# A change to a kernel

A Trainium2 kernel in Tile. Each change is traced through the code before it is run; then its result is given, and at the end why.

## The inputs

From the reference program:

~~~python
D_MODEL = 1024
BATCH = 1
SEQ = 1024
DEPTH = 2
N_MIXERS = 2
CONV_WIDTH = 3
HEAD_DIM = 64
N_Q_HEADS = D_MODEL // HEAD_DIM
N_KV_HEADS = 4
GROUP = N_Q_HEADS // N_KV_HEADS
WINDOW = 128
BLOCK = 128
D_FF = ((8 * D_MODEL // 3 + 255) // 256) * 256
QKV_WIDTH = (N_Q_HEADS + 2 * N_KV_HEADS) * HEAD_DIM
N_CONV_LAYERS = (DEPTH + 1) // 2
N_ATTN_LAYERS = DEPTH // 2
EPS = 1e-6
kernel_name = "hybrid_shortconv_swa_sink_alibi_swiglu"
_drawn_inputs = setup_inputs
def setup_inputs(seed: int = 0) -> dict:
    key = jax.random.key(seed)
    ks = jax.random.split(key, 14)
    f32 = jnp.float32
    d = D_MODEL
    def w(k, shape, fan_in):
        return jax.random.normal(k, shape, f32) * (fan_in ** -0.5)
    return {
        "x": jax.random.normal(ks[0], (BATCH, SEQ, d), f32),
        "conv_w_in": w(ks[1], (N_CONV_LAYERS, d, 3 * d), d),
        "conv_w": w(ks[2], (N_CONV_LAYERS, CONV_WIDTH, d), CONV_WIDTH),
        "conv_w_out": w(ks[3], (N_CONV_LAYERS, d, d), d),
        "attn_w_qkv": w(ks[4], (N_ATTN_LAYERS, d, QKV_WIDTH), d),
        "attn_q_gain": 1.0 + 0.05 * jax.random.normal(ks[5], (N_ATTN_LAYERS, HEAD_DIM), f32),
        "attn_k_gain": 1.0 + 0.05 * jax.random.normal(ks[6], (N_ATTN_LAYERS, HEAD_DIM), f32),
        "attn_sinks": 0.5 * jax.random.normal(ks[7], (N_ATTN_LAYERS, N_Q_HEADS), f32),
        "attn_w_o": w(ks[8], (N_ATTN_LAYERS, N_Q_HEADS * HEAD_DIM, d), N_Q_HEADS * HEAD_DIM),
        "norm_mixer": 1.0 + 0.05 * jax.random.normal(ks[9], (DEPTH, d), f32),
        "norm_ffn": 1.0 + 0.05 * jax.random.normal(ks[10], (DEPTH, d), f32),
        "ffn_w_gate_up": w(ks[11], (DEPTH, d, 2 * D_FF), d),
        "ffn_w_down": w(ks[12], (DEPTH, D_FF, d), D_FF),
    }
def setup_inputs(seed=0):
    import zlib
    import numpy as np
    out = dict(_drawn_inputs(seed))
    spreads = {}
    factors = {'attn_q_gain': 6.288, 'attn_k_gain': 6.275, 'attn_sinks': 200.0}
    for name, (base, spread) in spreads.items():
        noise = np.random.default_rng([zlib.crc32(name.encode()), seed]).standard_normal(out[name].shape)
        drawn = base * np.exp(spread * noise) if base else spread * noise
        out[name] = __import__('jax').numpy.asarray(drawn.astype(out[name].dtype))
    for name, factor in factors.items():
        out[name] = (out[name] * factor).astype(out[name].dtype)
    return out
~~~

## The kernel

This version passes the check below. Parts that the changes do not touch are left out, as marked.

~~~python
import heapq
from collections import deque
from contextlib import ExitStack
from types import SimpleNamespace
import concourse.bass as bass
import concourse.tile as tile
from concourse import mybir
from concourse._compat import with_exitstack
F32 = mybir.dt.float32
F32R = mybir.dt.float32r
AF = mybir.ActivationFunctionType
ALU = mybir.AluOpType
P = 128
D = 1024
T = 1024
NK = D // P
NB = T // P
HD = 64
NH = 16
DFF = 2816
NF = DFF // P
NCONV = 3
# ... lines 23 to 30 stand in the diff
C_SINK = C_CONV + NCONV * NK
C_QG = C_SINK + NK
C_KG = C_QG + 1
C_INVS = C_KG + 1
C_NEGS = C_INVS + NH
C_ONES = C_NEGS + NK
C_HALF = C_ONES + 1
C_ID = C_HALF + 2
C_DIST = C_ID + P
# ... lines 40 to 51 stand in the diff
KINDS = 7
SUMS = {2: 3, 3: 0, 5: 2, 6: 1}
GROUP = 4
HALF = T // 2
RING = 8
PAIRS = NF // 2
# ... lines 58 to 61 left out
def trunk_kernel(ctx: ExitStack, tc: tile.TileContext, xT, small, w_in, w_out, w_q, w_v, w_o, w_gu, w_dn, out):
# ... lines 63 to 67 left out
    def slot(tag, shape=(P, D), dtype=F32, bufs=1):
        uid[0] += 1
        return sb.tile(list(shape), dtype, tag=tag, name=f"{tag}_{uid[0]}", bufs=bufs)
    def pair_slot(tag):
        return slot(tag, (P, 2, D), F32R)
    def bank(tag):
        uid[0] += 1
        return pm.tile([P, 512], F32, tag=tag, name=f"{tag}_{uid[0]}", bufs=4 if tag == "acc" else 1)
    def plain(ap):
        return ap.bitcast(F32)
    class Weights:
        def __init__(self, tags=None):
            self.tags = tags
            self.raw = slot(tags[0]) if tags else slot("WR", bufs=2)
            self.hi = self.lo = None
        def alloc(self):
            if self.tags:
                self.hi, self.lo = (slot(t, dtype=F32R) for t in self.tags[1:])
                return
            self.hi = slot("WH", dtype=F32R, bufs=2)
            self.lo = slot("WL", dtype=F32R, bufs=2)
        def load(self, src, k0, n):
            c = slice(k0 * P, (k0 + n) * P)
            nc.sync.dma_start(self.raw[:, c].rearrange("p (k c) -> p k c", c=P), src)
        def load_pairs(self, src, k0, n):
            c = slice(k0 * P, (k0 + n) * P)
            p = slice(k0 // 2 * P, (k0 + n + 1) // 2 * P)
# ... lines 95 to 98 left out
        def split(self, k0, n, hi_eng, lo_eng):
            c = slice(k0 * P, (k0 + n) * P)
            if self.hi is None:
# ... lines 102 to 130 left out
    def product(ps, w, operands, n=None):
# ... lines 132 to 145 left out
        slot(tag, bufs=2)
# ... lines 147 to 150 left out
    X = [slot(f"X{k}") for k in range(NK)]
    ident = cst[:, C_ID : C_ID + P]
# ... lines 153 to 156 left out
    def finish_x(stage, m, first, hi_eng=act, ss_eng=pool, parts=1):
# ... lines 158 to 195 left out
        ps = bank("P3")
# ... lines 197 to 200 left out
    def token_r_rows():
        ss = state["ss"]
        one = slot("s0", (P, P), F32R)
        dve.memset(plain(one), 1.0)
        hi, lo = slot("G3", dtype=F32R), slot("G4", dtype=F32R)
# ... lines 206 to 225 left out
        ps = Acc()
# ... lines 227 to 231 left out
    def conv_layer(follow):
# ... lines 233 to 247 left out
        ps = bank("P3")
# ... lines 249 to 278 left out
        at = line.at
        line.end = -2 * 18 * MM
# ... lines 281 to 283 left out
        rows = [None, None]
# ... lines 285 to 300 left out
        for u in (0, 2):
            dst = [out_sums[i, u : u + 2][:, :, 0 : 4 * P] for i in range(4)]
            parts = [[w_out[2 * (u + i) + r][:, c] for i in (0, 1)] for r in (0, 1) for c in (0, 1)]
# ... lines 304 to 308 left out
        units, bank_at, ring_granule = tools.units, tools.bank_at, tools.ring_granule
# ... lines 310 to 336 left out
        def keep(name, ps, tag, t):
            it = {}
            def copy(i):
                if not it:
                    it["x"] = slot(tag)
                act.copy(it["x"][:, halves[i]], ps.half(i))
# ... lines 343 to 352 left out
        def part(p, odd, h):
            return lambda: X[2 * p + odd][:, halves[h]]
        def t2(p):
            def get():
                if p // 2 not in T2:
                    T2[p // 2] = slot("WL", (P, 2, HALF), bufs=2)
                return T2[p // 2][:, p % 2]
# ... lines 360 to 574 left out
        C_OF = {0: (0, 0), 1: (0, 0), 2: (0, 1), 3: (1, 1), 4: (1, 0), 5: (1, 1), 6: (0, 1)}
# ... lines 576 to 580 left out
        def out_product(u, k):
# ... lines 582 to 587 left out
            odd, h = C_OF[k]
            return get, 2 * u + odd, h
        def lead_in(done):
# ... lines 591 to 647 left out
            for k in range(1, KINDS):
                for u in range(GROUP):
                    get, m, h = out_product(u, k)
                    t = line.end
# ... lines 652 to 655 left out
                    else:
                        add_out(get, m, h, t + 0.05, ALU.subtract if k in (4, 6) else ALU.add)
                        done(h, m, t)
                if k == 4:
                    begin1 = line.end
            return begin1, line.end, s + 34.7
# ... lines 662 to 679 left out
                ("A2", "A3"),
                ("A4", "A5"),
            ),
        )
# ... lines 684 to 689 stand in the diff
    lo_half, hi_half = slice(0, HALF), slice(HALF, T)
    class Line:
        def __init__(self):
            self.end = 0.0
            self.parts = []
            self.heap = []
            self.n = 0
        def at(self, t, f, *args):
            self.n += 1
            heapq.heappush(self.heap, (t, self.n, f, args))
        def work(self, n, f, *args):
            self.parts.append((self.end, f, args))
            self.end += n * MM
# ... lines 703 to 706 left out
        def run(self):
            for t, f, args in self.parts:
# ... lines 709 to 711 left out
    def sums_of(a11, a12, a21, a22, s2, s3, s1, s4):
        return [
            lambda: dve.tensor_tensor(s3, a11, a21, ALU.subtract),
            lambda: dve.tensor_tensor(s2, a22, s3, ALU.subtract),
            lambda: dve.tensor_tensor(s4, a12, s2, ALU.subtract),
# ... lines 717 to 725 left out
    def added_sums(dst, parts, line, t, gap):
        def copy(i):
            if isinstance(parts[i], list):
                for j, part in enumerate(parts[i]):
                    nc.sync.dma_start(dst[i][j], part)
            else:
                nc.sync.dma_start(dst[i], parts[i])
        def add(to, of):
            nc.gpsimd.dma_start(dst[to], dst[of], accum_op=ALU.add)
        for i in range(4):
            line.at(t + 0.5 * gap * i, copy, i)
        for i, (to, of) in enumerate(((0, 2), (2, 3), (3, 0), (1, 3))):
            line.at(t + gap * (2.5 + i), add, to, of)
    def first_added_sums(layer, line, t, gap):
        tile_ = first_sums[layer]
        for u in (0, 2):
            dst = [tile_[i, u : u + 2][:, :, 0 : 4 * P] for i in range(4)]
            parts = [w_gu[layer, r * NF + u : r * NF + u + 2][:, :, c] for r, c in ((0, 0), (0, 1), (1, 0), (1, 1))]
# ... lines 744 to 749 left out
        raw = it["raw"]
# ... lines 751 to 760 left out
    def split_steps(out_hi, out_lo, raw, lo_eng=dve):
# ... lines 762 to 765 left out
    def split_steps_of_minus(out_hi, out_lo, raw, lo_eng=dve):
# ... lines 767 to 770 left out
    def scheme(line, ring_tags, before=None):
        at = line.at
        units = {}
        def rooms(tags):
# ... lines 775 to 805 left out
        def granule_work(it, n, ops_of, j, bank_of, start, stop):
            for e in range(n):
                def three(e=e):
# ... lines 809 to 814 left out
                    last = stop and e == n - 1
# ... lines 816 to 830 left out
            def get():
                if (u, name) not in units:
                    units[u, name] = bank(tag)
                return units[u, name]
            return get
        return SimpleNamespace(
            units=units,
            rooms=rooms,
# ... lines 839 to 861 left out
    def channel_mixer(layer, next_stage, src_of, operands, raw_tags, extra_tags, keep_tags, slots, begin_with=(), first_w=None, line=None, lead_in=None, before=None, follow=None):
        line = line or Line()
        at = line.at
# ... lines 865 to 870 left out
        units, rooms, ring, ring_room = tools.units, tools.rooms, tools.ring, tools.ring_room
# ... lines 872 to 906 left out
        def tail_part(h, m, ks):
# ... lines 908 to 911 left out
            for k in ks:
                def three(k=k):
                    hi, lo = w()
# ... lines 915 to 979 left out
            dve.scalar_tensor_tensor(X[m][:, c], X[m][:, c], g, units["rows", h], ALU.mult, ALU.mult)
# ... lines 981 to 1022 left out
        for odd in (0, 1):
# ... lines 1024 to 1218 left out
        def next_operand(m, h, t):
# ... lines 1220 to 1225 left out
            def lo():
# ... lines 1227 to 1230 left out
        def down_product(u, k, granules):
# ... lines 1232 to 1236 left out
            for g in granules:
                n = min(4, PAIRS - 4 * g)
                c = slice(4 * g * P, (4 * g + n) * P)
                last = 4 * g + n == PAIRS
# ... lines 1241 to 1287 left out
        for m in range(GROUP):
            dst = [down_sums[layer][m][i][:, 0 : PAIRS * P] for i in range(4)]
            parts = [w_dn[layer, 2 * m + r][:, c] for r in (0, 1) for c in (0, 1)]
            added_sums(dst, parts, line, steady_begins + 75.0 * m, 9.0)
        if layer == 0:
            first_added_sums(1, line, begin + 10.0, 18.0)
            for i, (u, n) in enumerate(((0, 2), (2, 2), (KEYS_AS_PAIR, 1))):
                dst = [q_sums[s, u : u + n][:, :, 0 : 4 * P] for s in range(4)]
                parts = [w_q[e, u : u + n][:, :, r] for e in (0, 1) for r in (0, 1)]
# ... lines 1297 to 1303 left out
        def load_hidden(k, i, t, t_split):
# ... lines 1305 to 1315 left out
            def lo():
# ... lines 1317 to 1351 left out
    def attention_layer():
        line = yield
        at = line.at
# ... lines 1355 to 1396 left out
        def operand_sums(p, tags, t):
            s = {}
            even, odd = 2 * p, 2 * p + 1
# ... lines 1400 to 1403 left out
                    s["tiles"] = [slot(tag, (P, 2, 2, HALF), F32R) for tag in tags]
# ... lines 1405 to 1425 left out
            def lo(i):
                dve.tensor_tensor(s["t"][i][:, 1], s["raw"][i], plain(s["t"][i][:, 0]), ALU.subtract)
            def store_one(i):
                nc.gpsimd.dma_start(q_ops[p, i], plain(s["t"][i]).rearrange("p j c -> p (j c)"))
            def store(i):
                dst = q_ops[p, 2 * i : 2 * i + 2].rearrange("k p c -> p k c")
                nc.gpsimd.dma_start(dst, plain(s["tiles"][i]).rearrange("p k j c -> p k (j c)"))
            at(t, first)
            for n, i in enumerate((0, 2, 1, 3)):
                at(t + 0.7 + 0.7 * n, sum_, i)
                at(t + 1.45 + 0.7 * n, hi, i)
                at(t + 3.5 + 0.7 * n, lo, i)
            for i in (0, 1) if len(tags) == 2 else range(4):
                at(t + 6.4, store if len(tags) == 2 else store_one, i)
        def project_v(q):
            ps = []
            for i in range(4):
                if i % 2 == 0:
                    pb = bank("acc")
                ps.append(pb[:, (i % 2) * 256 : (i % 2) * 256 + 256])
                t = slice((4 * q + i) * P, (4 * q + i + 1) * P)
                for k in range(NK):
                    wh, wl = it["wv"][k // 4]
                    c = slice((k % 4) * 256, (k % 4) * 256 + 256)
# ... lines 1450 to 1453 left out
        def keep_v(q, pair):
            if pair == 0:
                v.append(slot(f"A{4 + q}", (P, 4, NKV, 2, HD), F32R))
            two = []
            for i in (2 * pair, 2 * pair + 1):
                src = it["v", q][i].rearrange("p (g d) -> p g d", d=HD)
                rb = it["r"][:, 4 * q + i : 4 * q + i + 1]
                two.append((v[q][:, i, :, 0, :], v[q][:, i, :, 1, :], src, rb))
            for hi, lo, src, rb in two:
                act.activation(hi, src, AF.Copy, scale=rb)
            for hi, lo, src, rb in two:
                dve.scalar_tensor_tensor(lo, src, rb, plain(hi), ALU.mult, ALU.subtract)
        kz = {}
        def spread(eng, wide, y):
            copy = act.copy if eng is act else eng.tensor_copy
            copy(wide.rearrange("p (b h d) -> p b h d", b=4, h=2), y.unsqueeze(3).to_broadcast([P, 4, 2, HD]))
        def turn_blocks(pb, wide):
            for b in range(4):
                t = slice(b * P, (b + 1) * P)
                pe.transpose(pb[:, t], wide[:, t], ident)
        def scale_rows(raw, wide, q, pb):
            turn_blocks(pb, wide)
            c = slice(q * 512, q * 512 + 512)
            dve.tensor_tensor(raw[:, c], raw[:, c], pb, ALU.mult)
# ... lines 1478 to 1488 stand in the diff
                    it[name] = Weights()
                    nc.sync.dma_start(it[name].raw.rearrange("p (k c) -> p k c", k=n), src)
                at(t, f)
            def split_v(q):
                raw = it["wv", q].raw
                hi, lo = (slot(f"G{8 + 2 * i + q}", dtype=F32R) for i in (0, 1))
                dve.tensor_copy(hi, raw)
                dve.tensor_tensor(lo, raw, plain(hi), ALU.subtract)
                it.setdefault("wv", []).append((hi, lo))
# ... lines 1498 to 1503 stand in the diff
            operand_sums(0, ("A2", "A3"), t - 4.6)
            operand_sums(1, ("A0", "A1"), t + 1.5)
            operand_sums(2, ("A4", "A5"), t + 8.0)
            def mean():
                ps = bank("P3")
                for b in range(NB):
                    c = slice(b % 4 * P, (b % 4 + 1) * P)
                    pe.matmul(ps[:, b : b + 1], state["ss", b // 4][:, c], ones, start=True, stop=True)
                it["ps"] = ps
            def token_rows():
                m = slot("rs_m", (P, NB))
                it["r"], it["eps"] = slot("r", (P, NB)), slot("eps_r", (P, NB))
                dve.tensor_scalar(m, it["ps"][:, 0:NB], 1.0 / D, EPS, ALU.mult, ALU.add)
                dve.tensor_scalar(it["eps"], m, EPS, None, ALU.mult)
                rsqrt(it["r"], m, (P, NB))
            def part(g, e, i):
                if g not in kz:
                    kz[g] = pair_slot(f"A{g}"), pair_slot(f"A{g + 2}")
                hi, lo = kz[g]
                raw = key_raw[g]
                rows, rest = (slice(x * HD, (x + 1) * HD) for x in (e, 1 - e))
                if i == 0:
                    act.copy(hi[rows, e, :], raw[rows, :])
                elif i == 1:
                    dve.tensor_copy(hi[rest, e, :], raw[rows, :])
                elif i == 2:
                    eng = dve if (g, e) == (0, 0) else pool
                    eng.tensor_tensor(lo[rows, e, :], raw[rows, :], plain(hi[rows, e, :]), ALU.subtract)
                else:
                    act.copy(lo[rest, e, :], plain(lo[rows, e, :]))
            it["part"] = part
            def project_values(q):
                def f():
                    it["v", q] = project_v(q)
                line.work(51, f)
            project_values(0)
            line.work(4, mean)
            at(line.end + 0.05, token_rows)
            project_values(1)
            operand_sums(3, ("G8", "G10", "G9", "G11"), line.end + 0.1)
            first_pairs()
        Q = {}
        O = {}
        sums = {}
# ... lines 1548 to 1553 stand in the diff
        seq = [(KEYS_AS_PAIR, k) for k in KEY_ORDER] + [(u, k) for u in range(NK // 2) for k in QUERY_ORDER]
        n_first = 2 * KINDS
        rooms = {}
        even_raw = {}
        last_raw = {}
        def pair_rooms():
            wr = slot("WR", (P, 2, 4 * P), bufs=2)
            rooms["held"] = slot("WR", (P, 2, HALF), bufs=2)
            rooms["spare"] = slot("WH", (P, 2, HALF), F32R, bufs=2)
            rooms["odd"] = slot("WH", bufs=2)
            wl = [slot("WL", (P, 2, 4 * P), F32R, bufs=2) for _ in range(2)]
            g0 = slot("G0", (P, 2, 4 * P))
            rooms["raws"] = [x[:, i] for x in (wr, g0) for i in (0, 1)]
            rooms["grans"] = wl + [rooms["spare"], slot("G2", (P, 2, 4 * P), F32R)]
            rooms["banks"] = [bank(f"P{i}") for i in range(3)]
        def raw_room(j):
            return rooms["raws"][j % 4 if j < n_first else j % 2]
        def gran_room(j):
            return rooms["grans"][j % 4 if j < n_first - 1 else 2 if j == n_first - 1 else j % 2]
# ... lines 1573 to 1580 left out
        def split_granule(j, hi_eng=dve, lo_eng=pool):
            g, raw = gran_room(j), raw_room(j)
            act.copy(g[:, 0], raw) if hi_eng is act else hi_eng.tensor_copy(g[:, 0], raw)
            lo_eng.tensor_tensor(g[:, 1], raw, plain(g[:, 0]), ALU.subtract)
        def bank_of(u, k):
            four = rooms["banks"]
            return four[2] if k in (4, 5, 6) else four[(u + 1) % 2 if k != 1 else u % 2]
        def raw_of_even(u):
            name = "key" if u == KEYS_AS_PAIR else "query"
            if name not in even_raw:
                even_raw[name] = slot("G1" if u == KEYS_AS_PAIR else "G7")
                if u == KEYS_AS_PAIR:
                    key_raw[0] = even_raw[name]
            return even_raw[name]
# ... lines 1595 to 1601 stand in the diff
            if not last_raw:
                both = slot("XS7", (P, 2, D))
                last_raw[0] = both[:, 0], both[:, 1]
            return last_raw[0]
        def finish(u, k, soon):
            held = lambda i: rooms["held"][:, i]
            even = lambda h: raw_of_even(u)[:, halves_of[h]]
            odd = lambda h: raw_of_odd(u)[0][:, halves_of[h]]
            ps = lambda: bank_of(u, k)
            if k == 0:
                soon(lambda: act.copy(held(1), ps()))
            if k == 5:
                soon(lambda: act.activation(held(0), ps(), AF.Copy, scale=-1.0))
            if k == 2:
                soon(lambda: act.copy(even(1), ps()))
# ... lines 1617 to 1620 left out
            if k == 3:
                soon(lambda: act.activation(odd(0), ps(), AF.Copy, scale=-1.0))
                soon(lambda: dve.tensor_tensor(odd(1), held(0), ps(), ALU.subtract))
            if k == 4:
                soon(lambda: dve.tensor_tensor(odd(0), odd(0), ps(), ALU.subtract))
        def part_of_x(k, p):
            return xs[2 * p + (k != 0)][:, :, halves_of[k == 6]]
        def three(j, p, x):
            u, k = seq[j]
            ps, g = bank_of(u, k), gran_room(j)
            c = slice(p * P, (p + 1) * P)
            begin, end = k in (0, 1, 4, 5) and p == 0, p == NK // 2 - 1
            for i, (w, b) in enumerate(((0, 0), (0, 1), (1, 0))):
                pe.matmul(ps, g[:, w, c], x[:, b, :], start=begin and i == 0, stop=end and i == 2, skip_group_check=True)
                yield
        def first_pairs():
# ... lines 1637 to 1639 left out
            def squares(g, h):
                if h == 0:
                    s["side", g] = slot(f"G{5 + g}")
                c = halves_of[h]
                act.activation(s["side", g][:, c], key_raw[g][:, c], AF.Square)
            def stats(g):
                s["st", g] = bank("P3")
                head_stats(s["st", g], s["side", g], 0, NB)
# ... lines 1648 to 1654 left out
            def wide(g, q):
# ... lines 1656 to 1661 left out
                dve.scalar_tensor_tensor(raw, raw, qkg, s["rows"], ALU.mult, ALU.mult)
# ... lines 1663 to 1681 left out
            for j in range(n_first):
                begins[j] = line.end
                u, k = seq[j]
                for p in range(NK // 2):
# ... lines 1686 to 1692 left out
                    if (j, p) in ((11, 3), (12, 0), (12, 1), (12, 2)):
                        line.work(1, first.stats, {(11, 3): 4, (12, 0): 6, (12, 1): 0, (12, 2): 2}[j, p], 2)
                    if (j, p) == (12, 2):
                        for d, f in ((0.1, first.mean), (0.5, first.guess), (0.9, first.newton), (1.2, first.wide0), (2.9, first.wide1)):
                            at(line.end + d, f)
                    if p == 1 and j == 13:
                        line.work(2, first.rows0)
                t = line.end
# ... lines 1701 to 1709 left out
                if j == 9:
                    for i, d in enumerate((0.7, 0.06, 1.6, 3.1)):
                        at(t + d, it["part"], 0, 0, i)
# ... lines 1713 to 1733 left out
            pos["free"] = "P3"
            t = line.end
            at(t - 0.5, first.hi0)
            at(t - 0.5, first.hi1)
            at(t - 0.3, first.lo0)
            at(t - 0.3, first.lo1)
            for pair in (0, 1):
# ... lines 1741 to 1752 stand in the diff
                if "st" not in t:
                    t["st"] = bank(pos["free"])
                for b in range(b0, b0 + n, 2):
                    head_stats(t["st"], t["side"][b // 4][:, b % 4 * P : (b % 4 + 2) * P], b, 2)
# ... lines 1757 to 1763 left out
            def halves(e):
                rows = [slice(0, HD), slice(HD, P)]
                return rows[e], rows[1 - e]
            def raw_half(h, rows):
                return t["raw"][rows, h * 512 : h * 512 + 512].rearrange("p (s q) -> p s q", q=SUB)
# ... lines 1769 to 1775 stand in the diff
                q = Q[i][h]
                eng.tensor_tensor(q[rest, :, e, :], raw_half(h, rows), plain(q)[rows, :, e, :], ALU.subtract)
            rows_of = lambda h: scale_rows(t["raw"], t["side"][h], h, bank(pos["free"]))
            wide_of = lambda h: spread(pool, t["side"][h], t["y"][:, 4 * h : 4 * h + 4, :])
            if steps:
                shared = lambda h: spread(act, t["side"][h], t["y"][:, 4 * h : 4 * h + 4, :])
# ... lines 1782 to 1818 left out
            ):
                for f in fs:
                    plan(d + later, f)
        def key_blocks(b):
            return [1] if b == 0 else [0, 1]
        def sub_keys(b, sub):
            s = 2 * b + sub
            k0 = max(s - 2, 0) * SUB
# ... lines 1827 to 1833 stand in the diff
                kc = slice(k0, k0 + n)
                q = Q[i][b // 4][:, (2 * b + sub) % 8].rearrange("p e q -> p (e q)")
                pe.matmul(ps[:, sub, 0:n], q, hi[:, g, kc], start=True, stop=False)
                pe.matmul(ps[:, sub, 0:n], q, lo[:, g, kc], start=False, stop=True)
# ... lines 1838 to 1851 stand in the diff
                    u["ps"][:, sub, 0:n],
                    dist[:, KEYS - n :],
                    cst[:, C_NEGS + i : C_NEGS + i + 1],
                    sinks[:, i : i + 1],
# ... lines 1856 to 1859 left out
                u["live"].append(live)
                u["mx"].append(mx)
        def exponents(i, b):
            u = S[i, b]
            if i % 2 == 0 and b % 4 == 0:
                sums[i // 2, b // 4] = slot("den", (P, 8, 2), bufs=3)
            for sub in (0, 1):
                live = u["live"][sub]
# ... lines 1868 to 1914 stand in the diff
            act.copy(o, ps[0:HD])
            dve.tensor_tensor(o, ps[HD:P], o, ALU.add)
        def divide_steps(p, h, k):
            it = {}
            def sink():
                t = least[p, h]
                tiles = sinks[:, 2 * p : 2 * p + 2]
                pool.tensor_tensor(t, t, tiles.unsqueeze(1).to_broadcast([P, 8, 2]), ALU.subtract)
                act.activation(t, t, AF.Exp)
                pool.tensor_tensor(sums[p, h], sums[p, h], t, ALU.add)
            def wide():
# ... lines 1926 to 1928 left out
                it["wide"] = slot("s1", (P, HALF))
                spread(pool, it["wide"], d[:, 4 * k : 4 * k + 4, :])
            def rows():
                it["ps"] = bank(pos["free"])
                turn_blocks(it["ps"], it["wide"])
            def scale():
                c = slice(k * 2 * P, (k + 1) * 2 * P)
                o = O[p, h][:, :, c].rearrange("p e (s q) -> p s e q", q=SUB)
                dve.tensor_tensor(o, o, it["ps"].rearrange("p (s e q) -> p s e q", s=4, q=SUB), ALU.mult)
            return wide, rows, scale, sink
        due = {}
        divisions = {}
        for p in range(NK // 2):
            for h in (0, 1):
# ... lines 1943 to 1956 stand in the diff
        def plan(d, f):
            agenda.setdefault(pos["step"] + d, []).append(f)
        def planned_early():
            for f in agenda.pop(pos["step"] - 0.5, []):
                f()
        def planned():
            for f in agenda.pop(pos["step"], []):
                f()
            pos["step"] += 1
        def step(work, full=True):
# ... lines 1967 to 1972 stand in the diff
                pos["piece"] += 1
# ... lines 1974 to 1981 stand in the diff
                "H": lambda: at(2, turn_hi),
                "L": lambda: at(2, turn_lo),
                "P": piece,
                "k": planned_early,
                "K": planned,
            }
            for c in ORDER:
                calls[c]()
        o_split = {}
        def split_o(i, tag, d):
            o_split[i] = pair_slot(tag)
            for h in (0, 1):
                hi, lo = split_o_half(i, h, pool)
                plan(d + h, hi)
                plan(d + h + 0.5, lo)
        def split_o_half(i, h, lo_eng):
            hi, lo = (o_split[i][:, j, h * HALF : h * HALF + HALF] for j in (0, 1))
            raw = lambda: O[i // 2, h][:, i % 2, :]
            return (
                lambda: act.copy(hi, raw()),
                lambda: lo_eng.tensor_tensor(lo, raw(), plain(hi), ALU.subtract),
            )
        early = list(range(EARLY))
        late = list(range(EARLY, NK))
        def soon(f):
            plan(-0.5 if pos["piece"] == 0 else 0, f)
# ... lines 2008 to 2010 left out
        def room(n):
            if n >= 4 and n < 8:
                if n not in first_rooms:
                    first_rooms[n] = slot(("G8", "G10", "G11", "G9")[n - 4], (P, 2, HALF), F32R)
                return first_rooms[n]
            r = n if n < 4 else (n - 8) % 5
            return xs[2 * r][:, :, hi_half] if r < 4 else rooms["spare"]
        def load_operand(n):
            if n < len(loads):
                k, p = loads[n]
                src = q_ops[p, STREAMED.index(k)].rearrange("p (j c) -> p j c", c=HALF)
                nc.sync.dma_start(plain(room(n)), src)
# ... lines 2023 to 2029 left out
        def work_of_pairs():
            n = 0
            for j in range(n_first, len(seq)):
# ... lines 2033 to 2036 left out
                for p in range(NK // 2):
# ... lines 2038 to 2040 left out
                    for i in range(3):
                        next(steps)
                        n += 1
                        if i == 2 and streamed:
                            after_use(used["n"])
                            used["n"] += 1
# ... lines 2047 to 2056 stand in the diff
        yield
        E = mybir.EngineType
        with tc.manual_schedule(engines={E.PE, E.Activation, E.DVE, E.Pool, E.SP}):
            rooms["banks"] = [bank("acc") for _ in range(4)]
# ... lines 2061 to 2073 stand in the diff
            run(work)
            pos["values"] = None
            j = len(seq)
            w = SimpleNamespace(hi=gran_room(j)[:, 0], lo=gran_room(j)[:, 1])
            todo = [late[0], late[1]]
            free = ["XS4", "XS7"]
            first_w = {}
            for m in range(NK):
                acc = Acc()
                work = product(acc, w, o_split, len(early))
                for k in range(len(early)):
# ... lines 2085 to 2090 stand in the diff
                        for t, tag in ((NK - 2, "XS0"), (NK - 1, "XS2")):
                            o_split[t] = pair_slot(tag)
                            for i, f in enumerate(split_o_half(t, 0, dve)):
                                plan(0.5 + i, f)
                        both = slot("WR", (P, 2, len(late) * P), bufs=2)
                        for t, tag in enumerate(("WH", "WL")):
                            raw = both[:, t]
                            nc.sync.dma_start(raw.rearrange("p (k c) -> p k c", c=P), w_o[t][:, len(early) :, :])
# ... lines 2099 to 2111 stand in the diff
        begin_with = []
        for e in (0, 1):
            wide, rows, scale = divisions[NK // 2 - 1, 1, e]
            hi, lo = split_o_half(NK - 2 + e, 1, dve)
            begin_with += [(0.0 + 2.7 * e, wide), (2.6 + 2.5 * e, rows), (2.6 + 2.5 * e, scale), (6.5 + 1.2 * e, hi), (7.5 + 1.2 * e, lo)]
# ... lines 2117 to 2150 left out
def _small(inp):
    import numpy as np
    f = np.float32
    def cols(v):
        return v.reshape(-1, P).T
    c = np.zeros((P, C_END), f)
    gains = [inp["norm_mixer"][0], inp["norm_ffn"][0], inp["norm_mixer"][1], inp["norm_ffn"][1]]
    for s, g in enumerate(gains):
# ... lines 2159 to 2177 left out
    rows = np.arange(NH * HD).reshape(NH, HD)
# ... lines 2179 to 2194 left out
def kernel(**inputs):
# ... lines 2196 to 2200 left out
    args = [
        nc.dram_tensor(f"in_{n}", arrays[n].shape, mybir.dt.from_np(arrays[n].dtype), kind="ExternalInput").ap()
        for n in _NAMES
    ]
    args.append(nc.dram_tensor("out_0", (D, T), F32, kind="ExternalOutput").ap())
# ... lines 2206 to 2209 left out
~~~

## The check

Each version is built for the chip and then run in the instruction-level simulator with its race detector on. The run must end, and the outputs must be finite and agree with the reference within bounds. A version can fail by a data race, a semaphore race, a deadlock, NaN or inf, wrong values, a read of memory that it has not written, or a refusal by the build. The simulator fills memory that was never written with NaN and refuses most reads of bytes that still belong to an earlier tile. Tile gives a tile its slot at its first write; tiles of one tag take their slots in the order in which the code first writes them, while other ready work may be reordered; a deadlock over slots is found when the kernel is built. The race detector takes semaphore waits and drains, with what follows from them, as order. Queue order serves between TensorE's matmuls and transposes, except in the row-tile case below; on another engine it does not order a compute instruction's write after an earlier compute instruction's read, whatever the distance. It also counts as data races, when nothing orders them, two engines on one PSUM bank and 32-partition quadrant, reads included; two matmuls from different row tiles of one tiling mode into one bank and quadrant; and two Pool instructions in which different Q7 cores both read or both write the same 16 partitions, the cores being counted from each operand's start partition. A wait on an engine's compute instruction covers its earlier compute instructions. Most reads of SBUF or PSUM bytes last written under another tensor's name are refused, padding included.

## Change 1, to the kernel above

~~~diff
--- before.py
+++ after.py
@@ -23,8 +23,7 @@
 EPS = 1e-6
 MASKED = -1e30
 NKV = 4
-TILES = [0, 2, 1, 3, 4, 6, 5, 7]
-HEADS = [2 * i + e for i in TILES for e in range(2)]
+HEADS = list(range(NH))
 SLOPES = [2.0 ** (-8.0 * (h + 1) / NH) for h in HEADS]
 C_GAIN = 0
 C_CONV = C_GAIN + 4 * NK
@@ -40,12 +39,12 @@
 SUB = P // 2
 KEYS = 3 * SUB
 C_END = C_DIST + KEYS
-LAG = 4
+LAG = 6
 QUERY_ORDER = (0, 5, 2, 6, 1, 3, 4)
 KEY_ORDER = (0, 1, 5, 2, 6, 3, 4)
 KEYS_AS_PAIR = 4
 STREAMED = (5, 2, 3, 4)
-ORDER = "SPTMEDkPHLVOPK"
+ORDER = "SPTMEDkoPHLVOPK"
 EARLY = 4
 REST = 2
 WARM = 9
@@ -684,6 +683,7 @@
     q_sums = tc.dram_tile((4, GROUP + 1, P, 5 * P), F32, name="s4")
     q_ops = tc.dram_tile((4, 4, P, D), F32, name="q_ops")
     xres = [tc.dram_tile((P, T), F32, name=f"xres{m}") for m in range(NK)]
+    x_aside = {m: tc.dram_tile((P, T), F32, name=f"x_aside{m}") for m in range(NK - 3, NK)}
     first_sums = [tc.dram_tile((4, GROUP, P, 5 * P), F32, name=f"s1_{l}") for l in range(2)]
     down_sums = [[tc.dram_tile((4, P, (PAIRS + 1) * P), F32, name=f"s2_{l}_{u}") for u in range(GROUP)] for l in range(2)]
     hidden = [[tc.dram_tile((KINDS, 2, P, HALF), F32, name=f"h_{l}_{i}") for i in range(SLOTS)] for l in range(2)]
@@ -1478,11 +1478,14 @@
         s_bufs = []
         def score_buffers():
             g2 = slot("G2")
-            s_bufs.append(slot("s0", (P, 2, 2 * P)))
-            s_bufs.extend(g2[:, h * 512 : h * 512 + 512].rearrange("p (e c) -> p e c", e=2) for h in (0, 1))
+            s_bufs.append(slot("s0", (P, 2 * KEYS)))
+            s_bufs.extend(g2[:, h * 512 : h * 512 + 2 * KEYS] for h in (0, 1))
             for s in s_bufs:
-                pool.memset(s[:, 0, KEYS:], 0.0)
-                pool.memset(s[:, 1, 0:SUB], 0.0)
+                pool.memset(s[:, KEYS : KEYS + SUB], 0.0)
+        def last_x_back():
+            for m in x_aside:
+                X[m] = slot(f"X{m}")
+                nc.sync.dma_start(X[m], x_aside[m])
         def keys_and_values():
             def load(name, src, n, t):
                 def f():
@@ -1498,6 +1501,8 @@
             t = begin
             at(t - 150.0, act.preload_act_table_set, "natural_log_exp_and_others")
             at(t - 20.0, constants)
+            for m in x_aside:
+                at(t + 9.0 + 2.0 * (m - NK + 3), lambda m=m: nc.sync.dma_start(x_aside[m], X[m]))
             for q in (0, 1):
                 load(("wv", q), w_v[:, 4 * q : 4 * q + 4, :], 4, t + (-14.0, -12.5)[q])
                 at(t + (-9.3, -6.6)[q], split_v, q)
@@ -1548,6 +1553,7 @@
         least = {}
         S = {}
         PT = {}
+        parts = {}
         PV = {}
         key_raw = {}
         halves_of = (lo_half, hi_half)
@@ -1595,7 +1601,7 @@
         def raw_of_odd(u):
             if u == KEYS_AS_PAIR:
                 if 1 not in key_raw:
-                    key_raw[1] = slot("G4")
+                    key_raw[1] = slot("X6")
                 return key_raw[1], None
             if u + 1 < NK // 2:
                 return rooms["odd"], None
@@ -1741,12 +1747,15 @@
                 at(t + 0.1, keep_v, 1, pair)
             for d, f in ((0, first.rows1), (1, first.hi2), (1.5, first.hi3), (2, first.lo2), (3, first.lo3)):
                 agenda.setdefault(d, []).append(f)
+        def q_tag(i, h):
+            crossed = ("G5", "G4") if i // 2 % 2 == 0 else ("G4", "G5")
+            return ("G3", crossed[0])[h] if i % 2 == 0 else (crossed[1], "G6")[h]
         def keep_q(i, raw_of, side=None, later=0, steps=False):
             t = {}
             def squares(h):
                 if "raw" not in t:
                     t["raw"] = raw_of()
-                    wide = slot(f"G{5 + i % 2}") if side is None else side
+                    wide = slot("X5" if i % 2 else q_tag(i, 1)) if side is None else side
                     t["side"] = [wide[:, h * 512 : h * 512 + 512] for h in (0, 1)]
                 act.activation(t["side"][h], t["raw"][:, h * 512 : h * 512 + 512], AF.Square)
             def stats_of(b0=0, n=NB):
@@ -1769,7 +1778,7 @@
             def part_hi(h, e):
                 rows, _ = halves(e)
                 if e == 0:
-                    Q.setdefault(i, []).append(slot(f"G{(3, 5)[h] + i % 2}", (P, 8, 2, SUB), F32R))
+                    Q.setdefault(i, []).append(slot(q_tag(i, h), (P, 8, 2, SUB), F32R))
                 act.copy(Q[i][h][rows, :, e, :], raw_half(h, rows))
             def part_lo(h, e, eng=pool):
                 rows, rest = halves(e)
@@ -1827,7 +1836,7 @@
             return k0, (s + 1) * SUB - k0
         def scores(i, b):
             hi, lo = kz[i // 4]
-            g = i % 2
+            g = i // 2 % 2
             ps = bank("P0").rearrange("p (e c) -> p e c", e=2)
             for sub in (0, 1):
                 k0, n = sub_keys(b, sub)
@@ -1838,14 +1847,14 @@
             S[i, b] = {"ps": ps}
         def maxima(i, b):
             u = S[i, b]
-            s = s_bufs[(i * NB + b) % 3]
+            s = s_bufs[units.index((i, b)) % 3]
             if i % 2 == 0 and b % 4 == 0:
                 least[i // 2, b // 4] = slot("mx", (P, 8, 2), bufs=2)
             u["s"], u["live"], u["mx"] = s, [], []
             for sub in (0, 1):
                 _, n = sub_keys(b, sub)
-                end = (3 + sub) * SUB
-                live = s[:, sub, end - n : end]
+                end = (1 + sub) * KEYS
+                live = s[:, end - n : end]
                 mx = least[i // 2, b // 4][:, (2 * b + sub) % 8, i % 2 : i % 2 + 1]
                 dve.tensor_tensor_reduce(
                     live,
@@ -1868,47 +1877,50 @@
                 den = sums[i // 2, b // 4][:, (2 * b + sub) % 8, i % 2 : i % 2 + 1]
                 act.activation(live, live, AF.Exp, bias=u["mx"][sub], scale=-1.0, accum_out=den)
         def turn(i, b):
-            s = S.pop((i, b))["s"]
-            own, pos["free"] = ("P1", "P3") if b % 2 else ("P3", "P1")
-            ps = bank(own).rearrange("p (k e c) -> p k e c", k=2, e=2)
-            for kb in key_blocks(b):
-                for e in range(2):
-                    pe.transpose(ps[:, kb, e, :], s[:, e, kb * P : (kb + 1) * P], ident)
-            PT[i, b] = ps
+            u = S.pop((i, b))
+            own, pos["free"] = ("P1", "P3") if i % 2 else ("P3", "P1")
+            ps = bank(own)
+            for blk in range(b == 0, 3):
+                c = slice(blk * P, (blk + 1) * P)
+                pe.transpose(ps[:, c], u["s"][:, c], ident)
+            PT[i, b] = ps.rearrange("p (k c) -> p k c", c=P)
+        def part_tag(p, b, lo):
+            if b % 2 == 0:
+                return ("G0", "G8" if p == NK // 2 - 1 else "X7")[lo]
+            return ("G9" if p == NK // 2 - 1 else "X6", "G1")[lo]
         def turn_hi(i, b):
-            ps = PT[i, b]
-            both = slot(f"G{b % 2}", (P, 2, 2, 2, P), F32R)
-            f = key_blocks(b)[0]
-            act.copy(both[:, 0, f:], ps[:, f:])
-            PT[i, b] = (ps, both)
+            p, e = i // 2, i % 2
+            if e == 0:
+                parts[p, b] = [slot(part_tag(p, b, l), (P, 3, 2, P), F32R) for l in (0, 1)]
+            f = int(b == 0)
+            act.copy(parts[p, b][0][:, f:, e, :], PT[i, b][:, f:3])
         def turn_lo(i, b):
-            ps, both = PT[i, b]
-            f = key_blocks(b)[0]
-            dve.tensor_tensor(both[:, 1, f:], ps[:, f:], plain(both[:, 0, f:]), ALU.subtract)
-        def values(i, b):
-            both = PT.pop((i, b))[1]
-            th, tl = both[:, 0], both[:, 1]
-            kbs = key_blocks(b)
-            g = 2 * (i // 4) + i % 2
-            ps = pos["values"] if b % 2 and pos["values"] else bank("P2")
-            ps = ps[:, 0 : 2 * P].rearrange("p (e c) -> p e c", e=2)
-            for n, kb in enumerate(kbs):
-                blk = b - 1 + kb
-                first, last = n == 0, n == len(kbs) - 1
-                vb = v[blk // 4][:, blk % 4, g].rearrange("p l d -> p (l d)")
-                pe.matmul(ps, vb, th[:, kb], start=first, stop=False)
-                pe.matmul(ps, vb, tl[:, kb], start=False, stop=last)
-            p = i // 2
-            if b == 0 and i % 2 == 0:
+            p, e = i // 2, i % 2
+            f = int(b == 0)
+            hi, lo = parts[p, b]
+            dve.tensor_tensor(lo[:, f:, e, :], PT.pop((i, b))[:, f:3], plain(hi)[:, f:, e, :], ALU.subtract)
+        def values(p, b, sub):
+            if sub == 0:
+                ps = pos["values"] if b % 2 and pos["values"] else bank("P2")
+                PV[p, b] = ps.rearrange("p (s e c) -> p s e c", s=2, e=2)
+                terms = [(b - 1, 0, slice(0, P)), (b, 1, slice(0, SUB))]
+            else:
+                terms = [(b, 2, slice(0, P)), (b - 1, 1, slice(SUB, P))]
+            terms = [t for t in terms if t[0] >= 0]
+            ps = PV[p, b][:, sub]
+            todo = [(blk, k, rows, part) for blk, k, rows in terms for part in parts[p, b]]
+            for n, (blk, k, rows, part) in enumerate(todo):
+                vb = v[blk // 4][rows, blk % 4, p].rearrange("p l d -> p (l d)")
+                pe.matmul(ps, vb, part[rows, k], start=n == 0, stop=n == len(todo) - 1)
+            if b == 0 and sub == 0:
                 if p < 2:
                     for h in (0, 1):
                         O[p, h] = slot(f"G{8 + 2 * p + h}", (P, 2, HALF))
                 else:
                     both = slot(("A2", "XS6")[p - 2], (P, 2, 2, HALF))
                     O[p, 0], O[p, 1] = both[:, 0], both[:, 1]
-            PV[i, b] = ps
         def keep_o(i, b):
-            ps = PV.pop((i, b))
+            ps = PV[i // 2, b][:, :, i % 2]
             rows = slice((i % 2) * HD, (i % 2 + 1) * HD)
             o = O[i // 2, b // 4][rows, :, (b % 4) * P : (b % 4 + 1) * P].rearrange("p e (s q) -> p s e q", q=SUB)
             ps = ps.rearrange("p s (e q) -> p s e q", q=SUB)
@@ -1943,14 +1955,14 @@
                 for k in (0, 1):
                     *steps, sink = divide_steps(p, h, k)
                     divisions[p, h, k] = wide, rows, scale = steps
-                    n = 16 * p + 16 + 6 * h + 2 * k
+                    n = 16 * p + (18 if p < NK // 2 - 1 else 13 + 4 * h) + 4 * h + 2 * k
                     if k == 0:
                         due.setdefault(n - 4, []).append(sink)
                     due.setdefault(n - 2, []).append(wide)
                     due.setdefault(n, []).extend([rows, scale])
         for n in due:
             due[n].sort(key=lambda f: f.__name__ == "wide")
-        units = [(i, b) for i in range(NK) for b in range(NB)]
+        units = [(2 * p + e, b) for p in range(NK // 2) for b in range(NB) for e in range(2)]
         NU = len(units)
         pos = {"n": -LAG, "step": 0, "free": "P1", "piece": 0, "values": None}
         agenda = {}
@@ -1967,6 +1979,13 @@
             n = pos["n"]
             pos["n"] += full
             at = lambda d, f: f(*units[n - d]) if full and 0 <= n - d < NU else None
+            def value(d):
+                if full and 0 <= n - d < NU:
+                    i, b = units[n - d]
+                    values(i // 2, b, i % 2)
+            def rest(d, e):
+                if full and n % 2 == (d + e) % 2:
+                    at(d, keep_o)
             pos["piece"] = 0
             def piece():
                 next(work, None)
@@ -1974,8 +1993,9 @@
             calls = {
                 "S": lambda: at(0, scores),
                 "T": lambda: at(2, turn),
-                "V": lambda: at(3, values),
-                "O": lambda: at(3, keep_o),
+                "V": lambda: value(4),
+                "O": lambda: rest(5, 0),
+                "o": lambda: rest(5, 1),
                 "M": lambda: at(0, maxima),
                 "E": lambda: at(1, exponents),
                 "D": lambda: [f() for f in due.pop(n, [])] if full else None,
@@ -2047,10 +2067,10 @@
                         if i == 2 and p == NK // 2 - 1:
                             finish(u, k, soon)
                             if k == 1:
-                                keep_q(2 * u, lambda u=u: raw_of_even(u))
+                                keep_q(2 * u, lambda u=u: raw_of_even(u), later=1)
                             if k == 4:
                                 raw, side = raw_of_odd(u)
-                                keep_q(2 * u + 1, lambda raw=raw: raw, side, later=3 if u + 1 < NK // 2 else 2)
+                                keep_q(2 * u + 1, lambda raw=raw: raw, side, later=-0.5)
                         if n % 7 in (2, 4, 5, 0):
                             yield
         keys_and_values()
@@ -2061,13 +2081,13 @@
             pos["values"] = rooms["banks"][3]
             for n in (5, 6, 7):
                 load_operand(n)
-            for d, g, e in ((2, 0, 1), (5.5, 1, 0), (7, 1, 1)):
+            for d, g, e in ((3, 0, 1), (5.5, 1, 0), (7, 1, 1)):
                 for i, dd in enumerate((0, 0, 1.5 if g == 0 else 1, 4.5 if g == 0 else 3)):
                     plan(d + dd, lambda g=g, e=e, i=i: it["part"](g, e, i))
-            keep_q(1, lambda: rooms["odd"], later=4)
+            keep_q(1, lambda: rooms["odd"], later=-1)
             work = work_of_pairs()
             for _ in range(NB * (NK - 2)):
-                for i, n in ((0, 36), (1, 39), (2, 41), (3, 43)):
+                for i, n in ((0, 34), (1, 37), (2, 39), (3, 41)):
                     if pos["n"] == n:
                         split_o(i, ("A0", "XS1", "XS3", "XS5")[i], 0)
                 step(work)
@@ -2085,6 +2105,8 @@
                     if m + 1 < NK and k == 0:
                         w_next = Weights()
                         w_next.load(w_o[m + 1][:, 0 : len(early), :], 0, len(early))
+                    if m == 2 and k == 0:
+                        last_x_back()
                     if todo and pos["n"] >= 2 * NB * (todo[0] // 2 + 1) + 8:
                         split_o(todo.pop(0), free.pop(0), 0)
                     if m == NK - 1 and k == 0:
@@ -2099,13 +2121,13 @@
                             first_w[t] = {"w": slot(tag, (P, 2, len(late) * P), F32R, bufs=2)}
                             for i, f in enumerate(split_steps(first_w[t]["w"][:, 0], first_w[t]["w"][:, 1], raw)):
                                 plan(1 + t + 0.5 * i, f)
-                    step(work, full=(k != REST or m in (2, 5)) and pos["n"] < NU + 3)
+                    step(work, full=(k != REST or m in (1, 2, 4, 5)) and pos["n"] < NU + 4)
                     if m + 1 < NK and k in (1, 2):
                         w_next.split(2 * (k - 1), 2, act, pool)
                 run(work)
                 plan(0, lambda m=m, acc=acc: add_x(m, acc))
                 w = w_next
-            assert pos["n"] == NU + 3 and not todo
+            assert pos["n"] == NU + 4 and not todo
             while agenda:
                 planned_early()
                 planned()
~~~

### Trace

1. The hunks, in order.
- `HEADS` becomes the identity; `TILES` goes.
- `LAG` 4 to 6; `ORDER` gains `o`.
- New DRAM tiles `x_aside` for X5, X6, X7.
- Score buffers become flat `(P, 384)`; one memset on columns 192:256; new `last_x_back`.
- Three stores `X[m]` to `x_aside[m]` at t+9, t+11, t+13.
- `parts` dictionary.
- `key_raw[1]` moves from tag G4 to X6.
- `q_tag` spreads Q over G3 to G6; odd side tiles go to X5.
- `scores`: `g = i // 2 % 2`.
- `maxima`: buffer index from `units`, flat `live`.
- `turn`, `turn_hi`, `turn_lo`: three transposes, `parts` in G0, G1, X6, X7, G8, G9.
- `values(p, b, sub)`: four matmuls, two with 64 rows; `keep_o` reads `PV[i // 2, b][:, :, i % 2]`.
- Division times, unit order, `value(4)`, `rest(5, e)`, the `later` values, `part` and `split_o` times, the full-step count.

2. Does the head mapping hold? Tile i holds heads 2i and 2i+1, whose key head is i // 2. `kz[i // 4]` with `g = i // 2 % 2` gives 0 for i=0,1; 1 for i=2,3; 3 for i=6,7. `values` indexes `v[...][rows, blk % 4, p]` with p = i // 2, the same key head. The host-side lines that use `HEADS` are left out.

3. Score buffer layout. Sub 0 ends at 192, sub 1 at 384. For b≥1, s=2b: k0=(2b−2)·64, n=192, so columns 0:128 are block b−1 and 128:192 the first half of block b. For sub 1, k0=(2b−1)·64: columns 192:256 are the second half of b−1, 256:384 block b. For b=0, sub 0 has n=64 (128:192) and sub 1 has n=128 (256:384). Columns 192:256 are then not written by `maxima`, but `turn` transposes blocks 1 and 2, reading 128:384. `pool.memset(s[:, KEYS : KEYS + SUB], 0.0)` covers that range for the first trips. Later b=0 units find finite stale probabilities there, which land in rows 64:128 of block 1. The only term reading those rows is `(b - 1, 1, slice(SUB, P))`, dropped for b=0 by `t[0] >= 0`. Columns 0:128 are skipped by `range(b == 0, 3)`, so no unwritten byte is read.

4. Buffer rotation. Unit n writes buffer n % 3 at step n (`M`), exponentiates at n+1, is transposed at n+2. Unit n+3 overwrites at step n+3, after that `T` in program order, and Tile tracks the tile. The pairing of terms matches step 3: sub 0 uses block 0 with v[b−1] and block 1 rows 0:64 with v[b] rows 0:64; sub 1 uses block 2 with v[b] and block 1 rows 64:128 with v[b−1] rows 64:128. The arithmetic is consistent.

5. Timing of `parts`, `values`, `keep_o`. Units 2q and 2q+1 are turned at steps 2q+2 and 2q+3. `value(4)` runs sub 0 at 2q+4 and sub 1 at 2q+5, both after the two halves e are written. `O` (`rest(5, 0)`) fires at odd n: n=2q+5 keeps unit 2q, after `V` in `ORDER`. `o` fires at even n: n=2q+6 keeps unit 2q+1, before the next `V` asks for `bank("P2")`. The tags of `parts` alternate on b, and block b+2 reuses them at step 2q+6, after the last read at 2q+5. No slot cycle arises here.

6. The matmuls in `values`: do two row tiles write one bank? `ps = PV[p, b][:, sub]` is 128 partitions by 256 columns of one bank; `vb` has 128 columns, so all four quadrants are written. The order for b=1:
- step 6, sub 0: rows 0:128 (hi, lo), then rows 0:64 (hi, lo), columns 0:256;
- step 7, sub 1: rows 0:128 (hi, lo), then rows 64:128 (hi, lo), columns 256:512.

The Trainium skill, TensorE: Matmul & The Clock Gate, states that the row of the tile position follows the operands' start partition. `vb` and `part[rows, k]` both start at 0 for `slice(0, SUB)` and at 64 for `slice(SUB, P)`. These are two row tiles of the 64-row mode, on the same bank and quadrants. The Trainium skill, PSUM — Partial Sum Buffer, states that different row tiles may not access one bank together and that software must synchronise them. The check says TensorE queue order does not serve across row tiles, and Tile gives two TensorE instructions queue order only.

7. Does a wait chain order the rows-64:128 matmuls after the rows-0:64 ones? A TensorE wait on an instruction that itself waited on a TensorE instruction at or after the last sub-0 matmul would do it. With `ORDER = "SPTMEDkoPHLVOPK"`, step 6 issues `V` near its end; then `O` keeps unit 1's predecessor work only at odd n, so nothing reads this bank at step 6. In step 7:
- `S` takes P0 after `M` of step 6, which waited on step 6's `S`, issued before `V`.
- `T` reads a buffer exponentiated in step 6's `E`, and its bank was last read by `H`/`L` of step 5.
- `M`, `H`, `L` of step 7 do wait on TensorE work after step 6's `V`, but they feed step 8.
- `o` does not fire at odd n.
- `V` sub 1 reads `parts[0, 1]`, last written by `L` of step 5, and `v`.

The first read of the bank is `keep_o` at `O` of step 7, after sub 1. The regular chain gives no order. An occasional `P` piece or planned `rows_of` may wait on later vector work in some steps, yet there are 7 such blocks for each of 4 pairs, 28 trips, and ordinary pieces accumulate without such a wait. The full-array matmuls between the two pairs are ordered by queue only. For b=0 the 64:128 term is absent, so b=1 of p=0 is the first exposure.

8. X5 to X7. The stores read `X[m]` before tags X5, X6, X7 are reused, and slot release waits for them. `last_x_back` at m=2, k=0: with m=0 taking three full steps and m=1 four, n is 42+7=49. The last p=2 `parts` (units 46, 47) are read at steps 50 and 51, later in program order than the reload. The reload is issued on SP and waits for the release of X6 and X7; those matmuls need no later SP load shown, and p=3 uses G8, G9. Whether this blocks depends on `add_x` and weight lines left out. `add_x(5)` follows the reload.

9. Step count. Start −6, plus 48 gives 42. Full steps: m=1,2,4,5 give 4 each, m=0,3,6,7 give 3 each, total 28, capped at `NU + 4` = 68. The assert value is reached. `value(4)` for unit 63 runs at n=67 and `O` keeps unit 62 at n=67. Unit 63 needs `o` at n=68, which the loop does not run; the lines after the loop are left out and may run it.

10. Q tags. i=0: G3, G5; i=1: G4, G6; i=2: G3, G4; i=3: G5, G6. Each pair uses four distinct tags. The side tile of even i takes `q_tag(i, 1)` before that Q half. Release times depend on plan offsets left out. All tags exist already at 4 KiB or more; `parts` needs 3072 bytes, so SBUF does not grow.

11. Weighing. Layout, head mapping and counts close. A slot deadlock (steps 8, 10) is possible but not shown by the printed lines. The row-tile pair of steps 6 and 7 arises on every block b≥1 without a designed wait, and the detector counts it. The forecast is a PSUM data race in `values`.

Verdict before the run: it fails with a data race (chance of passing: 22 in 100).

### Result

The version failed with a data race.

~~~text
PsumBankConflict: PSUM bank conflict (core 0): PE WRITE(acc_1195_8419) and the earlier PE WRITE(acc_1195_8419) both use PSUM bank 3, partitions 0-31, and nothing orders them: the earlier instruction is PE instruction #4729 and engine PE is only synchronized with PE instructions through #4718. PSUM collision: two Tensor Engine matmuls from different row tiles (stationary operands at SBUF partitions 0 and 64, tiling mode 64x128) write the same PSUM bank quadrant (partitions 0-127 and 0-127) without ordering. The PE array runs different row tiles of one tiling mode concurrently; on trn2 this is NRT error 1004 (PSUM_COLLISION) at 4 or more fp32 columns per matmul and silently wrong sums at 1-2 columns.
Prior Instruction I-8702 :  PE Matmult out=[dt.float32@acc_1195_8419_set:[[512, 128], [1, 256]]] in=[dt.float32r@G1_1225_8635_set+256:[[768, 64], [1, 256]], dt.float32r@A4_1181_8312_set+512:[[2048, 64], [1, 128]]] start_tensor_calc=False stop_tensor_calc=True tile_size=(64, 128) tile_position=(0, 0) 
Current Instruction I-8727 :  PE Matmult out=[dt.float32@acc_1195_8419_set+256:[[512, 128], [1, 256]]] in=[dt.float32r@X6_1224_8634_set+49408:[[768, 64], [1, 256]], dt.float32r@A4_1181_8312_set+131072:[[2048, 64], [1, 128]]] start_tensor_calc=False stop_tensor_calc=False tile_size=(64, 128) tile_position=(64, 0) 
~~~

## Trying a fix

Steps 6 and 7 found it: rows 0:64 (I-8702, sub 0) and rows 64:128 (I-8727, sub 1) share bank 3, with PE synchronized only through #4718, before #4729. Reading sub 0 between them supplies the wait. Step 9's unit 63 also needs n=68.

~~~diff
--- before.py
+++ after.py
@@ -1920,10 +1920,17 @@
                     both = slot(("A2", "XS6")[p - 2], (P, 2, 2, HALF))
                     O[p, 0], O[p, 1] = both[:, 0], both[:, 1]
-        def keep_o(i, b):
+        def o_parts(i, b):
             ps = PV[i // 2, b][:, :, i % 2]
             rows = slice((i % 2) * HD, (i % 2 + 1) * HD)
             o = O[i // 2, b // 4][rows, :, (b % 4) * P : (b % 4 + 1) * P].rearrange("p e (s q) -> p s e q", q=SUB)
             ps = ps.rearrange("p s (e q) -> p s e q", q=SUB)
-            act.copy(o, ps[0:HD])
+            return o, ps
+        def begin_o(i, b):
+            o, ps = o_parts(i, b)
+            act.copy(o[:, 0], ps[0:HD, 0])
+        def keep_o(i, b):
+            o, ps = o_parts(i, b)
+            subs = slice(1 - i % 2, 2)
+            act.copy(o[:, subs], ps[0:HD, subs])
             dve.tensor_tensor(o, ps[HD:P], o, ALU.add)
         def divide_steps(p, h, k):
@@ -1959,6 +1966,7 @@
                     if k == 0:
                         due.setdefault(n - 4, []).append(sink)
-                    due.setdefault(n - 2, []).append(wide)
-                    due.setdefault(n, []).extend([rows, scale])
+                    if (p, h) != (NK // 2 - 1, 1):
+                        due.setdefault(n - 2, []).append(wide)
+                        due.setdefault(n, []).extend([rows, scale])
         for n in due:
             due[n].sort(key=lambda f: f.__name__ == "wide")
@@ -1984,4 +1992,7 @@
                     i, b = units[n - d]
                     values(i // 2, b, i % 2)
+            def early_o():
+                if n % 2 == 1:
+                    at(5, begin_o)
             def rest(d, e):
                 if full and n % 2 == (d + e) % 2:
@@ -1996,5 +2007,5 @@
                 "V": lambda: value(4),
                 "O": lambda: rest(5, 0),
-                "o": lambda: rest(5, 1),
+                "o": lambda: (rest(5, 1), early_o()),
                 "M": lambda: at(0, maxima),
                 "E": lambda: at(1, exponents),
@@ -2122,5 +2133,5 @@
                             for i, f in enumerate(split_steps(first_w[t]["w"][:, 0], first_w[t]["w"][:, 1], raw)):
                                 plan(1 + t + 0.5 * i, f)
-                    step(work, full=(k != REST or m in (1, 2, 4, 5)) and pos["n"] < NU + 4)
+                    step(work, full=(k != REST or m in (1, 2, 4, 5)) and pos["n"] < NU + 5)
                     if m + 1 < NK and k in (1, 2):
                         w_next.split(2 * (k - 1), 2, act, pool)
@@ -2128,5 +2139,5 @@
                 plan(0, lambda m=m, acc=acc: add_x(m, acc))
                 w = w_next
-            assert pos["n"] == NU + 4 and not todo
+            assert pos["n"] == NU + 5 and not todo
             while agenda:
                 planned_early()
~~~

`begin_o` reads sub 0 before sub 1; the same-bank wait holds TensorE until that read, which waits for every sub-0 matmul. `NU + 5` lets `o` keep unit 63 at n=68; 28 full steps suffice. The last half's `wide`, due at 67 and again in `begin_with`, now runs once. Risks: `O` takes its slot slightly earlier, and further races or late values that the first fault hid in the moved X, Q and `parts` tiles. Chance of passing: 66 in 100.

The patched version deadlocked.

~~~text
DeadlockException: Deadlock detected!
Tile G5_1454_10263 (needed by I-10264, InstTensorCopy from kernel.py::1782) is waiting for a slot of tag 'G5' of pool 'sb' (bufs=1); all of that tag's slots are held by G5_1356_9615.
If the tiles on a line above must be live at the same time, raise bufs= for their tag or give some of them another tag.
  line 2239, in kernel: with tile.TileContext(nc) as tc:
~~~

### A second try, on top of the first

The run shows no bank conflict, but the build stops before any race check. The first cause stands; its patch fell short. Line 1782 is `act.copy` in `part_hi`. G5_1454 is likely `Q[7][0]` and G5_1356 `Q[4][1]`, by `q_tag` and the name counts. `Q[4][1]` is last read by `scores(4, 7)` at n=46. The copy is likely queued on ScalarE by step 45, ahead of `begin_o`: TensorE had to run ahead and free G5. The patch made `V` of step 45 wait for `begin_o`, behind the blocked copy, while `S` of step 46 stands behind that `V`: a cycle. The order must come from work that needs no later ScalarE instruction. VectorE right after `M` fits: `S` of the next step already waits for that `M`.

~~~diff
--- before.py
+++ after.py
@@ -1928,5 +1928,5 @@
         def begin_o(i, b):
             o, ps = o_parts(i, b)
-            act.copy(o[:, 0], ps[0:HD, 0])
+            dve.tensor_copy(o[:, 0], ps[0:HD, 0])
         def keep_o(i, b):
             o, ps = o_parts(i, b)
@@ -2007,6 +2007,6 @@
                 "V": lambda: value(4),
                 "O": lambda: rest(5, 0),
-                "o": lambda: (rest(5, 1), early_o()),
-                "M": lambda: at(0, maxima),
+                "o": lambda: rest(5, 1),
+                "M": lambda: (at(0, maxima), early_o()),
                 "E": lambda: at(1, exponents),
                 "D": lambda: [f() for f in due.pop(n, [])] if full else None,
~~~

Sub 0's matmuls precede the same step's `S`, so the VectorE copy after `M` waits for nothing new. `V` of sub 1 waits for it, which still orders rows 64:128 after rows 0:64, and the blocked ScalarE copy no longer stands in the chain. O's first write moves to `M`; the printed earlier users of its tags finish steps before. Remaining risk: another run-ahead hidden in left-out plan offsets, or a race that the build stop still hides. Chance of passing: 66 in 100.

The patched version passed the check.

The pass confirms that the VectorE read orders the two row tiles without a slot deadlock; not run on a chip. It cures the fault, giving up some TensorE run-ahead, also at b=0, which lacks the second row tile. "waits for nothing new" fails at n=65 and n=67: `S` and `M` stop at n=63. The G5 owners were inferred from `q_tag` and the name counts, and the ScalarE position was guessed, because the plan offsets are left out; the `NU + 5` and `wide` hunks were not tested alone.

## Why change 1 failed

The rule that decides the first fault, from the check and from the Trainium skill, PSUM — Partial Sum Buffer: writes by different row tiles of one tiling mode to one bank and quadrant need synchronisation, and queue order is not enough. Before the change, `th[:, kb]` and `tl[:, kb]` kept all 128 rows, with zeros from the two `pool.memset` lines, so only one row tile was used.

The first try's deadlock has its own rule: where `tc.manual_schedule` fixes the engines' order, as here, a wait must not hang on an instruction queued behind one whose slot is freed only by work after that wait.

The message names error 1004 for such colliding writes on trn2; whether the full-array matmuls issued between this pair prevent the overlap was not run on a chip.

The trace in hindsight. Steps 6 and 7 decided it: the pair, the block b=1 of p=0 and the missing wait chain match the message. A clause of step 9 is false: it calls the lines after the loop left out, but the `while agenda` loop and `begin_with` are printed and contain no call of `step` or `keep_o`; of the attention layer's lines after the loop, only some within 2117 to 2150 are left out. Steps 2, 8, 9 and 10 rested partly on left-out lines. The failing version was built and reached the race detector, so the slot deadlock feared in steps 8 and 10 was not in the change; the G5 deadlock came with the first try, and the patched version has none. Step 9's second fault, `keep_o` of unit 63 due at n=68 while the loop ends at n=67, is likely real but was not run alone. If it is real, "counts close" in step 11 is false. The trace also missed that `wide` of the last half was due at n=67 and stood again in `begin_with`. The patched version runs n=68.

To carry over. When a change puts matmuls on different row tiles of one tiling mode, such as operands of 64 rows at start partitions 0 and 64, and aims both at one PSUM bank and quadrant, look for a semaphore wait or a drain, direct or through another engine, that orders the second after the first, on the last trips as well, or for separate banks or quadrants. When such a chain passes through another engine, check that this engine is not itself blocked on later TensorE work.
